# A change to a kernel

A Trainium2 kernel in raw Bass. Each change is traced through the code before it is run; then its result is given, and at the end why.

## The inputs

From the reference program:

~~~python
D_MODEL = 1024
BATCH = 1
SEQ = 1024
DEPTH = 1
DEC_BATCH = 8
DEC_SEQ = 16
PAST_LEN = 256
CHUNK = 64
RET_HEADS = 8
RET_DK = 64
RET_DV = 64
ATT_HEADS = 8
ATT_KV_HEADS = 2
ATT_HD = 64
IDX_HEADS = 8
IDX_DIM = 64
TOPK_MAX = 256
N_BUCKETS = 32
MAX_DISTANCE = 128
D_FF = 4 * D_MODEL
Q_BLOCK = 128
ROPE_BASE = 10000.0
EPS = 1e-6
RET_W = RET_HEADS * RET_DV
ATT_W = ATT_HEADS * ATT_HD
MIX_W = RET_W + ATT_W
SPLIT_SIZES = [RET_HEADS * RET_DK, RET_HEADS * RET_DK, RET_W, RET_W,
               ATT_W, ATT_KV_HEADS * ATT_HD, ATT_KV_HEADS * ATT_HD,
               IDX_HEADS * IDX_DIM, IDX_DIM, IDX_HEADS]
D_IN = sum(SPLIT_SIZES)
SPLIT_OFFSETS = [int(o) for o in np.cumsum(SPLIT_SIZES)[:-1]]
kernel_name = "hybrid_retention_dsa_stream_step"
_drawn_inputs = setup_inputs
def setup_inputs(seed: int = 0) -> dict:
    key = jax.random.key(seed)
    ks = jax.random.split(key, 16)
    nrm = lambda k, shape, s: jax.random.normal(k, shape, jnp.float32) * s
    return {
        "x_prompt": nrm(ks[0], (BATCH, SEQ, D_MODEL), 1.0),
        "x_sample": nrm(ks[1], (DEC_BATCH, DEC_SEQ, D_MODEL), 1.0),
        "state_ret": nrm(ks[2], (DEPTH, DEC_BATCH, RET_HEADS, RET_DK, RET_DV), 1.0),
        "cache_k": nrm(ks[3], (DEPTH, DEC_BATCH, PAST_LEN, ATT_KV_HEADS, ATT_HD), 1.0),
        "cache_v": nrm(ks[4], (DEPTH, DEC_BATCH, PAST_LEN, ATT_KV_HEADS, ATT_HD), 1.0),
        "cache_kidx": nrm(ks[5], (DEPTH, DEC_BATCH, PAST_LEN, IDX_DIM), 1.0),
        "w_in": nrm(ks[6], (DEPTH, D_MODEL, D_IN), D_MODEL ** -0.5),
        "w_out": nrm(ks[7], (DEPTH, MIX_W, D_MODEL), MIX_W ** -0.5),
        "w_up": nrm(ks[8], (DEPTH, D_MODEL, D_FF), D_MODEL ** -0.5),
        "w_down": nrm(ks[9], (DEPTH, D_FF, D_MODEL), D_FF ** -0.5),
        "g_pre_mix": 1.0 + nrm(ks[10], (DEPTH, D_MODEL), 0.05),
        "g_post_mix": 1.0 + nrm(ks[11], (DEPTH, D_MODEL), 0.05),
        "g_pre_ffn": 1.0 + nrm(ks[12], (DEPTH, D_MODEL), 0.05),
        "g_post_ffn": 1.0 + nrm(ks[13], (DEPTH, D_MODEL), 0.05),
        "rel_bias": nrm(ks[14], (N_BUCKETS, ATT_HEADS), 0.5),
    }
def setup_inputs(seed=0):
    import zlib
    import numpy as np
    out = dict(_drawn_inputs(seed))
    spreads = {}
    factors = {}
    for name, (base, spread) in spreads.items():
        noise = np.random.default_rng([zlib.crc32(name.encode()), seed]).standard_normal(out[name].shape)
        drawn = base * np.exp(spread * noise) if base else spread * noise
        out[name] = __import__('jax').numpy.asarray(drawn.astype(out[name].dtype))
    for name, factor in factors.items():
        out[name] = (out[name] * factor).astype(out[name].dtype)
    return out
~~~

## The kernel

This version passes the check below. Parts that the changes do not touch are left out, as marked.

~~~python
from contextlib import ExitStack
import concourse.bass as bass
from concourse import mybir
from concourse.alu_op_type import AluOpType as ALU
import numpy as np
ACT = mybir.ActivationFunctionType
AX = mybir.AxisListType
F32 = mybir.dt.float32
F32R = mybir.dt.float32r
P = 128
D = 1024
DC = D // P
SEQ, STREAMS, NEW, PAST = 1024, 8, 16, 256
PT = SEQ // P
TILES = PT + 1
TOK = TILES * P
HEADS, HD = 8, 64
# ... lines 18 to 21 left out
LS = PAST + NEW
# ... lines 23 to 34 left out
TOEP = 400
# ... lines 36 to 72 left out
    sp = np.zeros((P, 240))
# ... lines 74 to 92 left out
def hybrid_layer_kernel(nc, a, o):
    (y_p, y_s, st_p, ck_p, cv_p, ci_p, st_s, ck_s, cv_s, ci_s) = o
    x_p, x_s = a["x_prompt"][0], a["x_sample"].rearrange("b t d -> (b t) d")
# ... lines 96 to 103 left out
    def rows(p_dram, s_dram, t):
        return p_dram[t * P:(t + 1) * P] if t < PT else s_dram
# ... lines 106 to 109 left out
    toep_d = nc.dram_tensor("toeplitz_scratch", [HEADS, P, TOEP + 1], F32, kind="Internal").ap()
    with ExitStack() as top:
        sems, sem_scope = {}, top.enter_context(ExitStack())
        def sem(name):
            if name not in sems:
                sems[name] = sem_scope.enter_context(nc.semaphore(name))
            return sems[name]
        def clear_semaphores():
            used = [s.num for s in sems.values()]
            assert len(used) == max(used) - min(used) + 1
            with nc.Block() as blk:
                @blk.sync
                def _(sp):
                    sp.sem_clear(range(min(used), max(used) + 1))
            sem_scope.close()
            sems.clear()
        def alloc(ctx, name, shape, dt=F32):
            return ctx.enter_context(nc.sbuf_tensor(name, shape, dt))
        ident = alloc(top, "ident", [P, P])
# ... lines 129 to 134 left out
        selection = Selection(nc, score, m8[:])
        ring_scope = phase_a.enter_context(ExitStack())
        ring = WeightRing(nc, ring_scope, sem, w_in)
        norm_block(nc, a, x_p, x_s, rows, sem, ident, aT, ring, toep_d)
        index_block(nc, a, rows, sem, ident, aT, ring, akT, score, selection, iw_d,
                    (ck_pf, cv_pf, ci_pf, ck_sf, cv_sf, ci_sf))
        retention_block(nc, a, sem, ident, aT, ring, selection, mix, aq_d, st_p, st_s)
        ring_scope.close()
        clear_semaphores()
        attention_block(nc, a, sem, ident, aq_d, akT, score, selection, toep_d, mix, ck_pf, cv_pf, cv_s)
        phase_a.close()
        nT = aT
        raw = alloc(top, "raw", [P, 4, D])
        output_block(nc, a, x_p, x_s, rows, w_out, w_up, w_down, sem, ident, mix, hres, nT, raw)
        acc = alloc(top, "acc", [P, TILES, D])
        mlp_block(nc, w_up, w_down, sem, nT, raw, acc)
        final_block(nc, a, rows, sem, acc, hres, y_p, y_s)
def broadcast_row(ap_row):
    return ap_row.broadcast_to([P, ap_row.shape[1]])
def repeated(ap, axis, n):
    ap = ap.unsqueeze(axis)
    shape = list(ap.shape)
    shape[axis] = n
    return ap.broadcast_to(shape)
def norm_block(nc, a, x_p, x_s, rows, sem, ident, aT, ring, toep_d):
    with ExitStack() as ctx:
        onehot = ctx.enter_context(nc.sbuf_tensor("onehot", [BUCKETS, TOEP], F32))
        rbias = ctx.enter_context(nc.sbuf_tensor("rbias", [BUCKETS, HEADS], F32))
        toep = ctx.enter_context(nc.sbuf_tensor("toep", [HEADS, TOEP], F32))
        tbank = ctx.enter_context(nc.psum_tensor("n_toep", [P, 512], F32))
        bias_in, toep_mm, toep_sb, toep_out = (sem(f"n_{n}") for n in ("bias_in", "toep_mm", "toep_sb", "toep_out"))
        x = ctx.enter_context(nc.sbuf_tensor("n_x", [P, 2, D], F32))
        xn = ctx.enter_context(nc.sbuf_tensor("n_xn", [P, 2, D], F32))
        junk = ctx.enter_context(nc.sbuf_tensor("n_junk", [P, D], F32))
        gain = ctx.enter_context(nc.sbuf_tensor("n_gain", [P, D], F32))
        st = ctx.enter_context(nc.sbuf_tensor("n_st", [P, 4, TILES], F32))
        bank = [ctx.enter_context(nc.psum_tensor(f"n_ps{i}", [P, 512], F32)) for i in range(4)]
        const_in, x_in = sem("n_const_in"), [sem("n_x_in0"), sem("n_x_in1")]
        squared, mean, root, scaled = sem("n_squared"), sem("n_mean"), sem("n_root"), sem("n_scaled")
        turned, hi_done, lo_done, half_set = sem("n_turned"), sem("n_hi"), sem("n_lo"), sem("n_half")
        blk = ctx.enter_context(nc.Block())
        @blk.sync
        def _(sp):
            sp.dma_start(ident[:], a["ident"]).then_inc(const_in, 16)
            sp.dma_start(gain[:], broadcast_row(a["g_pre_mix"])).then_inc(const_in, 16)
            for t in range(TILES):
                if t >= 2:
                    sp.wait_ge(scaled, t - 1)
                sp.dma_start(x[:, t % 2], rows(x_p, x_s, t)).then_inc(x_in[t % 2], 16)
                if t == 2:
                    ring.load(sp, 0)
                    sp.dma_start(onehot[:], a["onehot"]).then_inc(bias_in, 16)
                    sp.dma_start(rbias[:], a["rel_bias"]).then_inc(bias_in, 16)
                if t in (3, 5, 7):
                    ring.load(sp, (t - 1) // 2)
            sp.wait_ge(toep_sb, 1)
            sp.dma_start(toep_d[:, :, 0:TOEP], repeated(toep[:], 1, P)).then_inc(toep_out, 16)
            sp.wait_ge(toep_out, 16)
        @blk.scalar
        def _(act):
            def square(t):
                act.wait_ge(x_in[t % 2], 16 * (t // 2 + 1))
                if t >= 1:
                    act.wait_ge(squared, t)
                nc.scalar.activation(junk[:], x[:, t % 2], ACT.Square,
                                     accum_out=st[:, 0, t:t + 1]).then_inc(squared, 1)
            square(0)
            for t in range(TILES):
                if t + 1 < TILES:
                    square(t + 1)
                for k in range(2):
                    act.wait_ge(turned, 2 * t + k + 1)
                    nc.scalar.activation(aT[0][:, 4 * k:4 * k + 4, t * P:(t + 1) * P],
                                         bank[2 * (t % 2) + k][:].rearrange("p (c n) -> p c n", c=4),
                                         ACT.Copy).then_inc(hi_done, 1)
                if t >= 4:
                    for c in (2 * (t - 4), 2 * (t - 4) + 1):
                        if c < DC:
                            ring.split_hi(act, c)
            act.wait_ge(toep_mm, 1)
            nc.scalar.activation(toep[:], tbank[0:HEADS, 0:TOEP], ACT.Copy).then_inc(toep_sb, 1)
        @blk.gpsimd
        def _(pool):
            nc.gpsimd.memset(st[:, 3, :], -0.5).then_inc(half_set, 1)
            pool.wait_ge(half_set, 1)
            for t in range(TILES):
                pool.wait_ge(squared, t + 1)
                nc.gpsimd.tensor_scalar(st[:, 1, t:t + 1], st[:, 0, t:t + 1], 1.0 / D, EPS,
                                        ALU.mult, ALU.add).then_inc(mean, 1)
                pool.wait_ge(mean, t + 1)
                nc.gpsimd.tensor_tensor(st[:, 2, t:t + 1], st[:, 1, t:t + 1], st[:, 3, t:t + 1],
                                        ALU.pow).then_inc(root, 1)
                if t >= 5:
                    ring.split_lo(pool, 2 * (t - 5))
                    ring.split_lo(pool, 2 * (t - 5) + 1)
        @blk.vector
        def _(dve):
            dve.wait_ge(const_in, 32)
            def scale(t):
                dve.wait_ge(root, t + 1)
                dve.wait_ge(x_in[t % 2], 16 * (t // 2 + 1))
                if t >= 2:
                    dve.wait_ge(turned, 2 * (t - 1))
                nc.vector.scalar_tensor_tensor(xn[:, t % 2], x[:, t % 2], st[:, 2, t:t + 1], gain[:],
                                               ALU.mult, ALU.mult).then_inc(scaled, 1)
            scale(0)
            for t in range(TILES):
                if t + 1 < TILES:
                    scale(t + 1)
                for k in range(2):
                    dve.wait_ge(hi_done, 2 * t + k + 1)
                    cols = (slice(None), slice(4 * k, 4 * k + 4), slice(t * P, (t + 1) * P))
                    nc.vector.tensor_tensor(aT[1][cols],
                                            bank[2 * (t % 2) + k][:].rearrange("p (c n) -> p c n", c=4),
                                            aT[0][cols].bitcast(F32), ALU.subtract).then_inc(lo_done, 1)
        @blk.tensor
        def _(pe):
            pe.wait_ge(const_in, 32)
            for t in range(TILES):
                pe.wait_ge(scaled, t + 1)
                if t >= 2:
                    pe.wait_ge(lo_done, 2 * (t - 1))
                for c in range(DC):
                    mm = nc.tensor.transpose(bank[2 * (t % 2) + c // 4][:, (c % 4) * P:(c % 4 + 1) * P],
                                             xn[:, t % 2, c * P:(c + 1) * P], ident[:])
                    if c % 4 == 3:
                        mm.then_inc(turned, 1)
            pe.wait_ge(bias_in, 32)
            nc.tensor.matmul(tbank[0:HEADS, 0:TOEP], rbias[:], onehot[:],
                             start=True, stop=True).then_inc(toep_mm, 1)
RING = 12
STREAM_START, STREAM_GAP = 2, 4
SELECT_INDEX, SELECT_SAMPLE = 500, 1200
SELECT_ATTEND = 1500
SELECT_FIRST, SELECT_SECOND = 1800, 1800
class WeightRing:
    def __init__(self, nc, ctx, sem, w_in):
        def z_pieces(raw, pair):
            return [(raw[:, :, 0:256], columns(w_in, O_AK, O_AK + 256)(pair)),
                    (raw[:, :, 256:320], columns(w_in, O_IK, O_IK + 64)(pair)),
# ... lines 275 to 287 left out
        self.blocks = [dict(cols=Z_COLS, dmas=3, pieces=z_pieces, through=(ix_proj, TILES)),
                       dict(cols=512, dmas=1, pieces=plain_pieces(O_IQ), through=(ix_proj, TILES + PT - 1))]
# ... lines 290 to 293 left out
        self.raw = ctx.enter_context(nc.sbuf_tensor("w_raw", [P, 2, 2, 512], F32))
        self.hi = ctx.enter_context(nc.sbuf_tensor("w_hi", [P, RING, 512], F32R))
# ... lines 296 to 298 left out
        self.arrived, count = [], [0, 0]
# ... lines 300 to 317 left out
    def split_hi(self, act, c):
        raw, hi, _ = self._views(c)
# ... lines 320 to 343 left out
def index_block(nc, a, rows, sem, ident, aT, ring, akT, score, selection, iw_d, caches):
# ... lines 345 to 357 left out
    with ExitStack() as ctx:
        sb = lambda n, s, dt=F32: ctx.enter_context(nc.sbuf_tensor(n, s, dt))
# ... lines 360 to 375 left out
        const_in = sem("ix_const_in")
        proj, evac = sem("ix_proj"), sem("ix_evac")
# ... lines 378 to 385 left out
        s_copied, taken = sem("ix_s_copied"), sem("ix_taken")
        blk = ctx.enter_context(nc.Block())
        @blk.sync
        def _(sp):
# ... lines 390 to 417 left out
        def _(act):
# ... lines 419 to 479 left out
        def _(pool):
            for c in range(DC, 3 * DC):
                ring.split_lo(pool, c)
            pool.wait_ge(z_kept_lo, TILES)
            for s in range(STREAMS):
                if s >= 2:
                    pool.wait_ge(s_scored, s - 1)
                for k in range(2):
                    nc.gpsimd.tensor_copy(kiT[k][:, s % 2, PAST:LS], ikT[k][:, SEQ + s * NEW:SEQ + (s + 1) * NEW]
                                          .bitcast(F32)).then_inc(p_new, 1)
        @blk.vector
        def _(dve):
# ... lines 492 to 554 left out
        def _(pe):
# ... lines 556 to 619 left out
            def past_turn(s):
# ... lines 621 to 624 left out
                nc.tensor.transpose(tq[s % 2][:, P:2 * P], past[:, s % 2, 1, :], ident[:]).then_inc(p_turned, 1)
# ... lines 626 to 629 left out
            pe.wait_ge(const_in, 16)
            past_turn(0)
            for s in range(STREAMS):
# ... lines 633 to 638 left out
                for k in range(2):
                    mm = nc.tensor.matmul(ix[s % 2][:, 0:LS], iqS[:, s], kiT[k][:, s % 2, :],
# ... lines 641 to 645 left out
class Selection:
    ORDER = [2, 3, PT] + list(range(4, PT))
    def __init__(self, nc, score, m8):
        self.nc, self.score, self.m8 = nc, score, m8
        self.dve = self.taken = None
# ... lines 651 to 653 left out
    def complete(self, t):
        while t in self.ORDER and t not in self.masked:
            if next(self.rounds, None) is None:
# ... lines 657 to 662 stand in the diff
    def wait(self):
        if self.count:
            self.dve.wait_ge(self.taken, self.count)
    def all_rounds(self):
        for t in self.ORDER:
            assert t in self.ready
            k, cells = (TOPK_S if t == PT else TOPK), self.score[t][:]
# ... lines 670 to 677 left out
                self.step(self.nc.vector.match_replace(cells, self.m8, cells, TAKEN))
                yield t, 2 * cells.shape[1]
# ... lines 680 to 685 stand in the diff
        while self.owed > 0:
            _, n = next(self.rounds, (None, self.owed))
            self.owed -= n
def retention_block(nc, a, sem, ident, aT, ring, selection, mix, aq_d, st_p, st_s):
# ... lines 690 to 692 left out
    with ExitStack() as ctx:
        sb = lambda n, s, dt=F32: ctx.enter_context(nc.sbuf_tensor(n, s, dt))
        cos2, sin2 = sb("cos2", [P, TILES, HD]), sb("sin2", [P, TILES, HD])
        decay = sb("decay", [P, 2, HEADS, P])
        rowdec, carry, own = sb("rowdec", [P, 2, PAIRS, 4]), sb("carry", [P, 2, PAIRS]), sb("own", [P, STREAMS])
        qkvg = sb("qkvg", [P, 4, 512])
        ra, rb = sb("ra", [P, 256]), sb("rb", [P, 256])
# ... lines 700 to 705 left out
        st = sb("rt_st", [P, 3, 2, 2])
        half = sb("rt_half", [P, 2])
        qm = sb("qm", [P, STREAMS * (P + NEW)])
# ... lines 709 to 713 left out
        ts = ctx.enter_context(nc.psum_tensor("rt_ts", [P, 2, 512], F32))
        to = ctx.enter_context(nc.psum_tensor("rt_to", [P, 2, 512], F32))
# ... lines 716 to 722 stand in the diff
        carried, th_done, sg_done = sem("rt_carried"), sem("rt_th_done"), sem("rt_sg_done")
        sq_done, ms_done, rs_done = sem("rt_sq"), sem("rt_ms"), sem("rt_rs")
# ... lines 725 to 727 left out
        st_out, s1_out, taken = sem("rt_st_out"), sem("rt_s1_out"), sem("rt_taken")
        blk = ctx.enter_context(nc.Block())
        unit = lambda r: (r // TILES, r % TILES)
        @blk.sync
        def _(sp):
            for dst, name in ((cos2, "cos2"), (sin2, "sin2"), (decay, "decay"), (rowdec, "rowdec"),
                              (carry, "carry"), (own, "own")):
                sp.dma_start(dst[:], a[name]).then_inc(const_in, 16)
# ... lines 736 to 740 left out
            def store_queries(t):
                sp.wait_ge(evac, NR + t + 1)
                sp.dma_start(aq_d[t * P:(t + 1) * P], qkvg[:, (NR + t) % 4, :]).then_inc(aq_out[t % 4], 16)
            state_in(0)
            LOADS = (0, 1, 4, 6)
            for i in range(NR + 4):
# ... lines 747 to 758 left out
                if t == PT - 1:
                    sp.wait_ge(carried, PT * (pr + 1))
                    sp.dma_start(st_p[0, 0, 2 * pr:2 * pr + 2].rearrange("h k e -> (h k) e"),
                                 state[:, (PT - 1) % 2]).then_inc(st_out, 16)
# ... lines 763 to 777 left out
        def _(act):
# ... lines 779 to 801 left out
            def out(r):
                act.wait_ge(o_done, r + 1)
                for b in range(2):
# ... lines 805 to 808 left out
                    nc.scalar.activation(sq[:, b * HD:(b + 1) * HD], to[:, b, 0:HD], ACT.Square,
                                         accum_out=st[:, 0, r % 2, b:b + 1]).then_inc(sq_done, 1)
# ... lines 811 to 828 left out
        def _(pool):
# ... lines 830 to 832 left out
            pool.wait_ge(const_in, 96)
            plan = split_points(2, TILES)
# ... lines 835 to 841 stand in the diff
                pool.wait_ge(rot_c, r + 1)
                if r >= 3:
                    pool.wait_ge(o_done, r - 2)
                nc.gpsimd.tensor_tensor(
                    rotd[:, r % 3].rearrange("p (b d) -> p b d", b=4),
                    rot[:, r % 2].rearrange("p (b d) -> p b d", b=4),
                    repeated(rowdec[:, kind, pr, :], 2, HD), ALU.mult).then_inc(rot_d, 1)
                if kind:
                    pool.wait_ge(evac, r + 1)
                    if pr >= 1:
                        pool.wait_ge(s1_done, pr)
                    for b in range(2):
                        v = qkvg[:, r % 4, 256 + 64 * b:320 + 64 * b]
                        nc.gpsimd.tensor_tensor(vm[:, b], repeated(v, 1, STREAMS),
                                                repeated(own[:], 2, HD),
                                                ALU.mult).then_inc(vm_done, 1)
            def norm(r):
# ... lines 859 to 861 left out
                nc.gpsimd.tensor_scalar(st[:, 1, r % 2, :], st[:, 0, r % 2, :], 4.0 / HD, 4.0 * EPS,
                                        ALU.mult, ALU.add).then_inc(ms_done, 1)
# ... lines 864 to 866 left out
                nc.gpsimd.tensor_tensor(st[:, 2, r % 2, :], st[:, 1, r % 2, :], half[:],
# ... lines 868 to 878 left out
        def _(dve):
            dve.wait_ge(const_in, 96)
            selection.enter(dve, taken)
            def rotate(r):
                pr, t = unit(r)
                dve.wait_ge(evac, r + 1)
# ... lines 885 to 898 stand in the diff
                    dve.wait_ge(og_done, 2 * (r - 3))
                nc.vector.scalar_tensor_tensor(sg[:, r % 4], th[:, r % 2], 1.0, qkvg[:, r % 4, 384:512],
                                               ALU.add, ALU.mult).then_inc(sg_done, 1)
            def weigh(r):
                pr, t = unit(r)
                if t == PT:
# ... lines 905 to 908 left out
                    q = qkT[:, r % 2, 0].rearrange("p (s i) -> p s i", i=NEW)
                    nc.vector.tensor_copy(qm[:].rearrange("p (s c) -> p s c", c=P + NEW)[:, :, 0:NEW],
# ... lines 911 to 914 left out
                nc.vector.tensor_tensor(sT[:, r % 2], ts[:, :, 0:P],
                                        decay[:, int(t == PT), 2 * pr:2 * pr + 2, :],
                                        ALU.mult).then_inc(s_dec, 1)
            def advance(r):
                pr, t = unit(r)
                dve.wait_ge(o_done, r + 1)
                if t < PT:
# ... lines 922 to 926 left out
                    else:
                        dve.wait_ge(carried, n)
                        nc.vector.scalar_tensor_tensor(state[:, t % 2], state[:, (t - 1) % 2],
                                                       carry[:, 0, pr:pr + 1], tu[:, 0:HD],
                                                       ALU.mult, ALU.add).then_inc(carried, 1)
                else:
# ... lines 933 to 935 left out
                    nc.vector.scalar_tensor_tensor(s1[:].rearrange("p s e -> p (s e)"),
                                                   s0[:].rearrange("p s e -> p (s e)"),
                                                   carry[:, 1, pr:pr + 1], tu[:],
                                                   ALU.mult, ALU.add).then_inc(s1_done, 1)
# ... lines 940 to 964 left out
        def _(pe):
# ... lines 966 to 1017 left out
            for i in range(NT):
                pr, t = unit(i)
                if i >= 2:
                    pe.wait_ge(evac, i - 1)
# ... lines 1022 to 1038 left out
def attention_block(nc, a, sem, ident, aq_d, akT, mask, selection, toep_d, mix, ck_pf, cv_pf, cv_s):
    NU = PT * HEADS
    NS = STREAMS
    KTS = [(0, P), (P, P), (2 * P, NEW)]
    with ExitStack() as ctx:
        sb = lambda n, s, dt=F32: ctx.enter_context(nc.sbuf_tensor(n, s, dt))
        qrow = sb("qrow", [P, 2, HEADS, 2, HD])
        srow = sb("srow", [P, 4 * P])
        krow = sb("krow", [P, 2, KV, 2, HD])
        qT = sb("qT", [P, 2, HEADS, P], F32R)
# ... lines 1049 to 1055 stand in the diff
        mx = sb("mx", [P, 3, HEADS])
        mxs = sb("mxs", [P, 2, NS])
# ... lines 1058 to 1062 left out
        vnew = sb("vnew", [NEW, STREAMS, P])
        kpT = sb("kpT", [P, 2, LS])
        ps = sb("ps", [P, 2, LS])
        psT = sb("psT", [P, 2, 3, P])
        os_ = sb("os", [P, 2, HD])
        qk = [ctx.enter_context(nc.psum_tensor(f"at_qk{i}", [P, D], F32)) for i in range(2)]
        tp = [ctx.enter_context(nc.psum_tensor(f"at_tp{i}", [P, 512], F32)) for i in range(3)]
        po = ctx.enter_context(nc.psum_tensor("at_po", [P, 512], F32))
        bias_in, toep_in, v_in = (sem(f"at_{n}") for n in ("bias_in", "toep_in", "v_in"))
        q_in, q_turned = [sem("at_q_in0"), sem("at_q_in1")], sem("at_q_turned")
        q_hi, q_lo = sem("at_q_hi"), sem("at_q_lo")
        near_done, qk_done, far_done, lg_done = (sem(f"at_{n}") for n in ("near", "qk", "far", "lg"))
        neg_done, exp_done = sem("at_neg"), sem("at_exp")
        p_turned, p_kept, pv_done, rd_done = (sem(f"at_{n}") for n in ("p_turned", "p_kept", "pv", "rd"))
# ... lines 1077 to 1081 left out
        s_out, taken = [sem("as_out0"), sem("as_out1")], sem("at_taken")
        blk = ctx.enter_context(nc.Block())
# ... lines 1084 to 1086 left out
        def stream_at(u, step):
            s, rest = divmod(u - STREAM_START - step, STREAM_GAP)
            return s if rest == 0 and 0 <= s < NS else None
        Q_ORDER = [PT] + list(range(PT))
# ... lines 1091 to 1112 left out
        def _(sp):
# ... lines 1114 to 1127 left out
            skew = lambda off, dims: bass.AP(toep_d.tensor, off, dims)
            head_size = P * (TOEP + 1)
            sp.dma_start(bias[:], skew(LS - P, [[TOEP, P], [head_size, HEADS], [1, 2 * P]])
                         ).then_inc(toep_in, 16)
            for h in range(HEADS):
                sp.dma_start(bias_s[h * NEW:(h + 1) * NEW, :],
                             skew(h * head_size + LS - PAST, [[TOEP, NEW], [1, LS]])).then_inc(toep_in, 16)
            sp.dma_start(vt[:], cv_pf.rearrange("(t p) n -> p t n", p=P)).then_inc(v_in, 16)
            sp.dma_start(fold[:], a["fold"]).then_inc(bias_in, 16)
            sp.dma_start(vnew[:], cv_s[0].rearrange("b t g d -> t b (g d)")).then_inc(v_in, 16)
            queries_in(2)
            def caches_in(s):
# ... lines 1140 to 1147 left out
            for u in range(NU + 3):
# ... lines 1149 to 1152 left out
                if s is not None:
                    sp.wait_ge(s_o, s + 1)
                    r0 = SEQ + s * NEW
                    for h in range(HEADS):
                        sp.dma_start(mix[r0:r0 + NEW, 512 + 64 * h:576 + 64 * h],
                                     os_[h * NEW:(h + 1) * NEW, s % 2, :]).then_inc(s_out[s % 2], 16)
# ... lines 1159 to 1164 left out
            for b in range(2):
                sp.wait_ge(oa_out[b], 16 * PT // 2)
                sp.wait_ge(s_out[b], 16 * HEADS * NS // 2)
        @blk.scalar
        def _(act):
# ... lines 1170 to 1191 left out
            def keep_probs_s(s):
# ... lines 1193 to 1198 left out
                nc.scalar.activation(psT[0:NEW, s % 2, 2], bank[0:NEW, 256:384], ACT.Copy).then_inc(s_kept, 1)
            def exps(u):
# ... lines 1201 to 1204 left out
                L = P * (t + 1)
# ... lines 1206 to 1215 left out
            for u in range(NU + 3):
# ... lines 1217 to 1225 left out
                    exp_s(stream_at(u, 2))
                if stream_at(u, 4) is not None:
                    keep_probs_s(stream_at(u, 4))
        @blk.vector
        def _(dve):
            dve.wait_ge(toep_in, 16 * (1 + HEADS))
            def logits_s(s):
                dve.wait_ge(s_qk, s + 1)
                if s >= 2:
                    dve.wait_ge(s_turned, s - 1)
                nc.vector.tensor_tensor_reduce(ps[:, s % 2], bank_of("logits", s)[:, 0:LS], bias_s[:], 0.125, LOWEST,
                                               ALU.add, ALU.max, mxs[:, 0, s:s + 1]).then_inc(s_lg, 1)
                dve.wait_ge(s_lg, s + 1)
                nc.vector.tensor_scalar(mxs[:, 1, s:s + 1], mxs[:, 0, s:s + 1], -1.0, None,
                                        ALU.mult).then_inc(s_neg, 1)
# ... lines 1241 to 1243 left out
            def out_s(s):
# ... lines 1245 to 1248 left out
                nc.vector.tensor_scalar(os_[:, s % 2], bank_of("out", s)[:, 0:HD], rdens[:, s:s + 1], None,
                                        ALU.mult).then_inc(s_o, 1)
            selection.enter(dve, taken)
            far = 0
            def logits(u):
                nonlocal far
                t, h = head(u)
# ... lines 1256 to 1269 stand in the diff
                if u >= 8:
                    dve.wait_ge(exp_done, u - 7)
                start = LOWEST
                if L > w:
                    nc.vector.tensor_tensor_reduce(pr[:, u % 3, 0:L - w], qk[u % 2][:, 0:L - w],
                                                   mask[t][:, 0:L - w], 0.125, LOWEST, ALU.add, ALU.max,
                                                   mx[:, 0, h:h + 1]).then_inc(far_done, 1)
                    far += 1
# ... lines 1278 to 1284 stand in the diff
                                        ALU.mult).then_inc(neg_done, 1)
            def invert(t):
# ... lines 1287 to 1290 left out
            def out(t):
# ... lines 1292 to 1295 left out
                nc.vector.tensor_tensor(oa[:, t % 2].rearrange("p (h d) -> p h d", h=HEADS),
                                        po[:].rearrange("p (h d) -> p h d", h=HEADS),
                                        repeated(rden[:], 2, HD), ALU.mult).then_inc(oa_done, 1)
# ... lines 1299 to 1308 left out
            for u in range(NU + 3):
# ... lines 1310 to 1319 left out
                if stream_at(u, 5) is not None:
                    out_s(stream_at(u, 5))
# ... lines 1322 to 1327 stand in the diff
            def claim(kind, n):
# ... lines 1329 to 1352 left out
            def keys_turn(s):
# ... lines 1354 to 1356 left out
                nc.tensor.transpose(bank[:, P:2 * P], kp[:, s % 2, 1], ident[:]).then_inc(k_turned, 1)
            def qk_s(s):
# ... lines 1359 to 1361 left out
                pe.wait_ge(bias_in, 16)
# ... lines 1363 to 1366 left out
                nc.tensor.matmul(out[:, 0:LS], fold[:, s], mask[PT][:], start=False, stop=True).then_inc(s_qk, 1)
# ... lines 1368 to 1384 left out
            def qk_u(u):
# ... lines 1386 to 1388 left out
                L = P * (t + 1)
# ... lines 1390 to 1397 left out
            def turn_u(u):
                t, h = head(u)
                pe.wait_ge(exp_done, u + 1)
                for n in range(first_turn[u], first_turn[u + 1]):
                    _, k0, m = turns[n]
# ... lines 1403 to 1407 left out
            def pv_u(u):
# ... lines 1409 to 1413 left out
                for n in range(first_turn[u], first_turn[u + 1]):
                    _, k0, m = turns[n]
# ... lines 1416 to 1442 left out
def output_block(nc, a, x_p, x_s, rows, w_out, w_up, w_down, sem, ident, mix, hres, nT, raw):
    with ExitStack() as ctx:
        sb = lambda n, s, dt=F32: ctx.enter_context(nc.sbuf_tensor(n, s, dt))
# ... lines 1446 to 1451 left out
        junk = sb("ob_junk", [P, D])
        st = sb("ob_st", [P, 6, TILES])
# ... lines 1454 to 1457 left out
        m_in, x_in = [sem("ob_m_in0"), sem("ob_m_in1")], [sem("ob_x_in0"), sem("ob_x_in1")]
# ... lines 1459 to 1464 left out
        blk = ctx.enter_context(nc.Block())
        @blk.sync
        def _(sp):
# ... lines 1468 to 1498 left out
        def _(act):
# ... lines 1500 to 1530 left out
        def _(pool):
            nc.gpsimd.memset(half[:], -0.5).then_inc(half_set, 1)
            for c in range(0, DC, 2):
                pool.wait_ge(w_hi, c + 1)
                nc.gpsimd.tensor_tensor(w[1][:, c], raw[:, c % 4], w[0][:, c].bitcast(F32),
                                        ALU.subtract).then_inc(w_lo[0], 1)
            pool.wait_ge(half_set, 1)
            for t in range(TILES):
                for j in range(2):
                    n = 2 * t + j
                    pool.wait_ge(sq_done, n + 1)
                    nc.gpsimd.tensor_scalar(st[:, 3 * j + 1, t:t + 1], st[:, 3 * j, t:t + 1], 1.0 / D, EPS,
                                            ALU.mult, ALU.add).then_inc(ms_done, 1)
                    pool.wait_ge(ms_done, n + 1)
                    nc.gpsimd.tensor_tensor(st[:, 3 * j + 2, t:t + 1], st[:, 3 * j + 1, t:t + 1], half[:],
                                            ALU.pow).then_inc(rs_done, 1)
                    if j == 0:
                        pool.wait_ge(t_done, t + 1)
                        pool.wait_ge(x_in[t % 2], 16 * (t // 2 + 1))
                        nc.gpsimd.tensor_tensor(h[:, t % 2], h[:, t % 2], x[:, t % 2], ALU.add).then_inc(h_done, 1)
        @blk.vector
        def _(dve):
# ... lines 1553 to 1586 left out
        def _(pe):
# ... lines 1588 to 1621 left out
def mlp_block(nc, w_up, w_down, sem, nT, raw, acc):
# ... lines 1623 to 1626 left out
    with ExitStack() as ctx:
        sb = lambda n, s, dt=F32: ctx.enter_context(nc.sbuf_tensor(n, s, dt))
# ... lines 1629 to 1640 left out
        blk = ctx.enter_context(nc.Block())
# ... lines 1642 to 1646 left out
        def _(sp):
            def body(i, first):
                for k in range(2):
                    if first and k == 0:
                        continue
                    if first:
                        sp.wait_ge(o_lo_v, 2)
                    sp.wait_ge(u_lo, 2 * i + k)
                    sp.dma_start(raw_u, w_up.rearrange("(c p) n -> p c n", p=P)
                                 [:, :, bass.ds((2 * i + k) * FB, FB)]).then_inc(u_in, 16)
                    sp.wait_ge(d_lo, 2 * i + k)
                    sp.dma_start(raw_d, w_down[bass.ds((2 * i + k) * FB, FB), :]
                                 .rearrange("(c p) n -> p c n", p=P)).then_inc(d_in, 16)
            pairs(sp, body)
        @blk.scalar
        def _(act):
# ... lines 1663 to 1707 left out
        def _(pool):
            def split(n, k, opening=False):
                if opening:
                    for j in (0, 2):
                        c = slice(2 * j, 2 * j + 2)
                        pool.wait_ge(o_hi, j + 1)
                        nc.gpsimd.tensor_tensor(wu[1][:, k, c], raw_u[:, c], wu[0][:, k, c].bitcast(F32),
                                                ALU.subtract).then_inc(o_lo_p if j == 0 else u_lo, 1)
                else:
                    pool.wait_ge(u_hi, n + 1)
                    nc.gpsimd.tensor_tensor(wu[1][:, k], raw_u, wu[0][:, k].bitcast(F32),
                                            ALU.subtract).then_inc(u_lo, 1)
                pool.wait_ge(d_hi, n + 1)
                nc.gpsimd.tensor_tensor(wd[1][:, k], raw_d, wd[0][:, k].bitcast(F32),
                                        ALU.subtract).then_inc(d_lo, 1)
            def body(i, first):
                for k in range(2):
                    split(2 * i + k, k, first and k == 0)
            pairs(pool, body)
        @blk.vector
        def _(dve):
# ... lines 1729 to 1736 left out
            def add(di, t, b, opening):
# ... lines 1738 to 1769 left out
        def _(pe):
# ... lines 1771 to 1812 left out
def final_block(nc, a, rows, sem, acc, hres, y_p, y_s):
    with ExitStack() as ctx:
        sb = lambda n, s, dt=F32: ctx.enter_context(nc.sbuf_tensor(n, s, dt))
        gain, junk = sb("fn_gain", [P, D]), sb("fn_junk", [P, 2, D])
        h, y = sb("fn_h", [P, TILES, D]), sb("fn_y", [P, 4, D])
        st, half = sb("fn_st", [P, 3, TILES]), sb("fn_half", [P, 1])
# ... lines 1819 to 1821 left out
        blk = ctx.enter_context(nc.Block())
        @blk.sync
        def _(sp):
            sp.dma_start(gain[:], broadcast_row(a["g_post_ffn"])).then_inc(gain_in, 16)
            for t in range(TILES):
                sp.dma_start(h[:, t], hres[t * P:(t + 1) * P]).then_inc(h_in[t], 16)
            for t in range(TILES):
                sp.wait_ge(y_done, t + 1)
                sp.dma_start(rows(y_p, y_s, t), y[:, t % 4]).then_inc(y_out[t % 4], 16)
            for i in range(4):
                sp.wait_ge(y_out[i], 16 * len(range(i, TILES, 4)))
        @blk.scalar
        def _(act):
            for t in range(TILES):
                if t >= 2:
                    act.wait_ge(sq_done, t - 1)
                nc.scalar.activation(junk[:, t % 2], acc[:, t], ACT.Square,
                                     accum_out=st[:, 0, t:t + 1]).then_inc(sq_done, 1)
        @blk.gpsimd
        def _(pool):
            def add(t):
                pool.wait_ge(n_done, t + 1)
                pool.wait_ge(h_in[t], 16)
                nc.gpsimd.tensor_tensor(y[:, t % 4], y[:, t % 4], h[:, t], ALU.add).then_inc(y_done, 1)
            nc.gpsimd.memset(half[:], -0.5).then_inc(half_set, 1)
            pool.wait_ge(half_set, 1)
            for t in range(TILES):
                pool.wait_ge(sq_done, t + 1)
                nc.gpsimd.tensor_scalar(st[:, 1, t:t + 1], st[:, 0, t:t + 1], 1.0 / D, EPS,
                                        ALU.mult, ALU.add).then_inc(ms_done, 1)
                pool.wait_ge(ms_done, t + 1)
                nc.gpsimd.tensor_tensor(st[:, 2, t:t + 1], st[:, 1, t:t + 1], half[:], ALU.pow).then_inc(rs_done, 1)
                if t >= 1:
                    add(t - 1)
            add(TILES - 1)
        @blk.vector
        def _(dve):
            dve.wait_ge(gain_in, 16)
            for t in range(TILES):
                dve.wait_ge(rs_done, t + 1)
                if t >= 4:
                    dve.wait_ge(y_out[t % 4], 16 * (t // 4))
                nc.vector.scalar_tensor_tensor(y[:, t % 4], acc[:, t], st[:, 2, t:t + 1], gain[:],
                                               ALU.mult, ALU.mult).then_inc(n_done, 1)
# ... lines 1866 to 1884 left out
~~~

## The check

Each version is built for the chip and then run in the instruction-level simulator with its race detector on. The run must end, and the outputs must be finite and agree with the reference within bounds. A version can fail by a data race, a semaphore race, a deadlock, NaN or inf, wrong values, a read of memory that it has not written, or a refusal by the build. The simulator fills memory that was never written with NaN and refuses most reads of bytes that still belong to an earlier tile.

## Change 1, to the kernel above

~~~diff
--- before.py
+++ after.py
@@ -657,6 +657,7 @@
                 break
     def enter(self, dve, taken):
         self.dve, self.taken, self.count = dve, taken, 0
+        self.count_at = {}
     def step(self, ins):
         ins.then_inc(self.taken, 1)
         self.count += 1
@@ -680,6 +681,7 @@
             self.wait()
             self.step(self.nc.vector.tensor_scalar(cells, cells, BETWEEN, MASKED, ALU.is_gt, ALU.mult))
             self.masked.add(t)
+            self.count_at[t] = self.count
             yield t, cells.shape[1]
     def run(self, elements):
         self.owed += elements
@@ -716,7 +718,7 @@
         tu = ctx.enter_context(nc.psum_tensor("rt_tu", [P, 512], F32))
         const_in, s0_in = sem("rt_const_in"), sem("rt_s0_in")
         proj, evac = sem("rt_proj"), sem("rt_evac")
-        rot_ab, rot_c, rot_d = sem("rt_rot_ab"), sem("rt_rot_c"), sem("rt_rot_d")
+        rot_a, rot_b, rot_c, rot_d = (sem(f"rt_rot_{n}") for n in "abcd")
         turned, kept = sem("rt_turned"), sem("rt_kept")
         s_done, s_dec = sem("rt_s_done"), sem("rt_s_dec")
         o_done, ou_done = sem("rt_o_done"), sem("rt_ou_done")
@@ -835,7 +837,14 @@
             def rotate(r):
                 pr, t = unit(r)
                 kind = int(t == PT)
-                pool.wait_ge(rot_ab, 2 * (r + 1))
+                pool.wait_ge(evac, r + 1)
+                if r >= 1:
+                    pool.wait_ge(rot_c, r)
+                nc.gpsimd.tensor_tensor(ra[:].rearrange("p (b d) -> p b d", b=4),
+                                        qkvg[:, r % 4, 0:256].rearrange("p (b d) -> p b d", b=4),
+                                        repeated(cos2[:, t], 1, 4), ALU.mult).then_inc(rot_a, 1)
+                pool.wait_ge(rot_a, r + 1)
+                pool.wait_ge(rot_b, r + 1)
                 if r >= 2:
                     pool.wait_ge(turned, r - 1)
                 nc.gpsimd.tensor_tensor(rot[:, r % 2], ra[:], rb[:], ALU.add).then_inc(rot_c, 1)
@@ -885,14 +894,12 @@
                 if r >= 1:
                     dve.wait_ge(rot_c, r)
                 x = qkvg[:, r % 4, 0:256].rearrange("p (b d) -> p b d", b=4)
-                nc.vector.tensor_tensor(ra[:].rearrange("p (b d) -> p b d", b=4), x,
-                                        repeated(cos2[:, t], 1, 4), ALU.mult).then_inc(rot_ab, 1)
                 rbv = rb[:].rearrange("p (b d) -> p b d", b=4)
                 nc.vector.tensor_tensor(rbv[:, :, 0:32], x[:, :, 32:64],
                                         repeated(sin2[:, t, 0:32], 1, 4), ALU.mult)
                 nc.vector.tensor_tensor(rbv[:, :, 32:64], x[:, :, 0:32],
                                         repeated(sin2[:, t, 32:64], 1, 4),
-                                        ALU.mult).then_inc(rot_ab, 1)
+                                        ALU.mult).then_inc(rot_b, 1)
             def open_gate(r):
                 dve.wait_ge(th_done, r + 1)
                 if r >= 4:
@@ -1049,7 +1056,7 @@
         kT = [sb(f"kT_{n}", [P, KV, SEQ], F32R) for n in ("hi", "lo")]
         aqS = sb("aqS", [P, STREAMS, 4, NEW])
         bias, bias_s = sb("bias", [P, HEADS, 2 * P]), sb("bias_s", [P, LS])
-        near = sb("near", [P, HEADS, 2 * P])
+        near = sb("near", [P, 2, HEADS, 2 * P])
         vt = sb("vt", [P, PT, P])
         pr = sb("probs", [P, 3, D])
         pT = sb("pT", [P, 3, 512])
@@ -1256,14 +1263,11 @@
                 L = P * (t + 1)
                 w = min(L, 2 * P)
                 if h == 0:
-                    selection.complete(t)
+                    dve.wait_ge(near_done, t + 1)
+                if h == 4 and t + 1 < PT:
+                    selection.complete(t + 1)
+                if h == 0:
                     selection.wait()
-                    if t >= 1:
-                        dve.wait_ge(lg_done, u)
-                    m = repeated(mask[t][:, L - w:L], 1, HEADS)
-                    nc.vector.tensor_tensor(near[:, :, 2 * P - w:], bias[:, :, 2 * P - w:], m,
-                                            ALU.add).then_inc(near_done, 1)
-                    dve.wait_ge(near_done, t + 1)
                 dve.wait_ge(qk_done, u + 1)
                 if u >= 3:
                     dve.wait_ge(p_turned, first_turn[u - 2])
@@ -1278,7 +1282,7 @@
                     dve.wait_ge(far_done, far)
                     start = mx[:, 0, h:h + 1]
                 nc.vector.tensor_tensor_reduce(pr[:, u % 3, L - w:L], qk[u % 2][:, L - w:L],
-                                               near[:, h, 2 * P - w:], 0.125, start, ALU.add, ALU.max,
+                                               near[:, t % 2, h, 2 * P - w:], 0.125, start, ALU.add, ALU.max,
                                                mx[:, 1, h:h + 1]).then_inc(lg_done, 1)
                 dve.wait_ge(lg_done, u + 1)
                 nc.vector.tensor_scalar(mx[:, 2, h:h + 1], mx[:, 1, h:h + 1], -1.0, None,
@@ -1322,6 +1326,18 @@
                 if u % HEADS == 2 and u > HEADS:
                     out(u // HEADS - 1)
                 selection.run(SELECT_ATTEND)
+        @blk.gpsimd
+        def _(pool):
+            pool.wait_ge(toep_in, 16)
+            for t in range(PT):
+                w = min(P * (t + 1), 2 * P)
+                if t in selection.count_at:
+                    pool.wait_ge(taken, selection.count_at[t])
+                if t >= 2:
+                    pool.wait_ge(lg_done, HEADS * (t - 1))
+                nc.gpsimd.tensor_tensor(near[:, t % 2, :, 2 * P - w:], bias[:, :, 2 * P - w:],
+                                        repeated(mask[t][:, P * (t + 1) - w:], 1, HEADS),
+                                        ALU.add).then_inc(near_done, 1)
         @blk.tensor
         def _(pe):
             readers = dict(keys=k_kept, logits=s_lg, probs=p_kept, turned=s_kept, out=s_o)
~~~

### Trace

1. The diff, in order.
 - `Selection.enter` sets `self.count_at = {}`, and `all_rounds` stores `self.count_at[t] = self.count` after the masking step of tile t.
 - `retention_block` replaces `rot_ab` with `rot_a` and `rot_b`.
 - Pool's `rotate` gains the `ra` product (reads `qkvg`, `cos2`; increments `rot_a`). The vector `rotate` loses it and ends in `rot_b`.
 - `near` grows from `[P, HEADS, 2P]` to `[P, 2, HEADS, 2P]`.
 - In `logits`, the `near` addition is removed with its `lg_done` wait; `complete` moves to h == 4 of the tile before.
 - The reduce reads `near[:, t % 2, h, ...]`.
 - A Pool program is new in `attention_block`. It waits on `toep_in`, `taken` and `lg_done`, reads `bias` and `mask[t]`, writes `near`, and increments `near_done`.

2. `count_at`. Does the Pool program see the filled dictionary? It comes after the vector program, and that program fills the entries through `selection.run` and `selection.complete`. The `first_turn` and `far` code also lives on program-building order, but whether each function runs at its decorator is not printed. In definition order the entries exist. `enter` in attention empties the dictionary and sets the count to 0 beside the fresh semaphore `at_taken`, so tiles masked in retention get no entry. Their masking was issued in an earlier block. The values stored are the counts after the masking step, and every increment of `taken` comes from the vector engine in its FIFO order, so the wait names one increment.

3. Retention, Pool side. Trip r = 0: `pool.wait_ge(evac, 1)`, no `rot_c` wait, `ra` written, `rot_a` = 1. Pool then waits `rot_a` >= 1 and `rot_b` >= 1, adds, and `rot_c` = 1. Trip r = 1: `evac` >= 2, `rot_c` >= 1, so the previous read of `ra` has finished before it is overwritten. Trip r = 10: `rot_c` >= 10, then `rot_a` >= 11 and `rot_b` >= 11. `cos2` is covered by `pool.wait_ge(const_in, 96)`, six DMAs of 16, the full total. Pool may not touch PSUM, and `ra`, `qkvg` and `cos2` are all SBUF tensors. The Trainium skill says consecutive Pool instructions are no barrier between cores; the semaphore wait on `rot_a` stands there, as asked.

4. Retention, vector side. The first half of `rb` carries no increment, and the second carries `rot_b`. Both are on the strict FIFO vector queue, and Pool waits for the second. `rb` is reused only after `dve.wait_ge(rot_c, r)`, and `rot_c` follows the read of `rb`. Does something refill `qkvg[:, r % 4]` while Pool still reads it? The read precedes `rot_c`, which feeds `rot_d` and the later transposes. The waits on the evacuation that reuses the slot are left out, so that point is not decided by printed lines. Nothing printed shows an opening.

5. The double buffer `near`. Growth is 8 × 256 × 4 = 8192 bytes per partition. The total cannot be formed from the printed lines. Slot reuse: tile t overwrites slot t % 2, last read by tile t − 2, whose eight units end with `lg_done` = 8(t − 1). At t = 2 the wait is 8, at t = 7 it is 48. These match `lg_done` counting one per u. `near_done` counts one per t, and the vector engine waits t + 1 at h == 0. Closed.

6. Deadlock. Vector unit u = 16 (t = 2, h = 0) waits `near_done` >= 3. Pool at t = 2 waits `lg_done` >= 8, reached at u = 7. At t = 7, Pool needs `count_at[7]`, issued by u = 52, and the vector engine first blocks on it at u = 56. For t = 0 and t = 1 there are no `count_at` entries, since `ORDER` starts at 2. No cycle.

7. Far reads and the mask. `mask[t][:, 0:L - w]` is still read by the vector engine after `selection.wait()` at h == 0, which waits for every step issued so far, those of tile t included. Pool and vector both only read the finished mask. The slice `mask[t][:, P * (t + 1) - w:]` has width w provided `score[t]` is P(t + 1) wide; its allocation is left out. Matching shapes at t = 0 would be `[P, 8, 128]` on all three operands.

8. The first wait of the new Pool program: `pool.wait_ge(toep_in, 16)`. Who increments `toep_in`? The sync program issues `sp.dma_start(bias[:], ...).then_inc(toep_in, 16)` and at once, with no wait between, eight copies `sp.dma_start(bias_s[h * NEW:...], ...).then_inc(toep_in, 16)`. Nine DMAs share the semaphore; the total is 16 × 9 = 144.
 - Is 16 reached only by the `bias` copy? The Trainium skill's DMA page says completion is not FIFO per issuing engine, and that when DMAs in flight share a semaphore a count can be filled by a later DMA's completions. Each `bias_s` copy adds 16 too, and on HWDGE with few engines it posts the unused part of its 16 at once.
 - `bias` is by far the larger: 128 partitions × 8 heads × 256 floats, 1 MiB. A `bias_s` copy is 16 × 272 floats, about 17 KB. A small copy can fill the 16 while `bias` is landing.

9. Does another wait cover it? At t = 0 Pool has no entry in `count_at` and no `lg_done` wait, so its first instruction reads `bias[:, :, 128:]` straight after the wait on 16. The vector program does wait `toep_in, 16 * (1 + HEADS)`, which is 144, but Pool waits on nothing from the vector engine before t = 0. That full wait formerly protected the `near` addition, when it ran on the vector queue; the move to Pool left it behind. At t = 1 there is again no vector wait. So the wait can be met by increments of nine different copies, and the read of `bias` is unordered with its DMA write.

10. Weighing. Retention, slot reuse and the selection order close on printed lines; the SBUF total and the `score` widths stay unseen. The partial wait on `toep_in` is in the program on every schedule: a threshold that several unordered increments can satisfy. The detector should report it at the wait, as a semaphore race, with the unordered read of `bias` as its consequence. The forecast is a failure by a semaphore race, a data race being the next likeliest report.

Verdict before the run: it fails with a semaphore race (chance of passing: 6 in 100).

### Result

The version failed with a semaphore race.

~~~text
SemaphoreRace: Pool (I-8668) waits for semaphore $184 at_toep_in >= 16, which can be met by SP (I-7084) (incremented it to 16) and also by SP (I-7092) (incremented it to 144): on hardware the wait may pass after either.
~~~

## Trying a fix

Steps 8 and 9 found this fault. The Pool wait `at_toep_in >= 16` can be met by SP I-7084, counted at 16, or by I-7092, the ninth of nine unordered copies, counted at 144. Pool must wait for all nine, as the vector program does.

~~~diff
--- before.py
+++ after.py
@@ -1329,5 +1329,5 @@
         @blk.gpsimd
         def _(pool):
-            pool.wait_ge(toep_in, 16)
+            pool.wait_ge(toep_in, 16 * (1 + HEADS))
             for t in range(PT):
                 w = min(P * (t + 1), 2 * P)
~~~

The threshold becomes 16 × 9 = 144, the whole total of the semaphore, so no increment is left uncounted and the `bias` write lands before Pool reads it. SP's nine copies wait for nothing from Pool, so no cycle appears. The remaining risk is a second fault that the first hid: the tensor engine's order behind the mask of tile `PT`, or the refill of a `qkvg` slot, both resting on left-out lines. A pass is likely. Chance of passing: 86 in 100.

The patched version passed the check.

The run confirms that the full total of 144 clears the report and hides no second fault in this check; the patched version was not run on a chip. The patch cures the fault and keeps the rest of change 1. "Pool must wait for all nine" is false: Pool reads only `bias`, so a separate semaphore for that copy would also do. Pool gives up starting before the `bias_s` copies land. The forecast's two risks guessed at left-out lines.

## Why change 1 failed

The rule that decides the case is the message's: a wait that different, mutually unordered increments can meet names none of them. Where all the increments are those of DMA copies, as here, one that the wait did not count is safe only when it is ordered after the wait or after the increments that the wait counted, and the copies on `toep_in` are ordered after neither. Before the change, `bias` was read on the vector queue behind `dve.wait_ge(toep_in, 16 * (1 + HEADS))`.

A chip could be harmed: the Trainium skill's DMA page reports stale reads on trn2 when in-flight DMAs share a semaphore. This kernel on a chip: not run.

The trace in hindsight. Step 8 decided it, by listing every increment of `toep_in`; step 9 confirmed that Pool has no other cover at t = 0. One clause in step 8, on posting "the unused part of its 16 at once", does not bear on this case: the `bias_s` copies have a slowest dim of 16 on both sides, so by the skill page k = 16 and 16 − 16 = 0 is left over. Step 2 rested on unprinted lines about when each engine's function runs, step 4 on the `qkvg` refill waits, step 5 on the space total and step 7 on the `score` widths. Step 10 is false where it says that retention and the selection order close on printed lines: step 4 left the `qkvg` refill open, and step 2 left open when each function runs. The patched version differs from the failing one in a single line and passed the check, so none of these points made the check fail.

To carry over. When a read moves to another engine with a smaller threshold on the same DMA semaphore, list every DMA that increments it: a wait for less than the full total names no particular copy when the copies are in flight together.
